# A change to a kernel

A Trainium2 kernel in raw Bass. Each change is traced through the code before it is run; then its result is given, and at the end why.

## The inputs

From the reference program:

~~~python
D_MODEL = 1024
BATCH = 1
SEQ = 1024
DEPTH = 1
CHUNK = 64
EPS = 1e-6
ROPE_THETA = 10000.0
GLA_HEADS = 4
GLA_DK = 64
GLA_DV = 128
GLA_GATE_RANK = 16
GLA_TAU = 16.0
DSA_HEADS = 4
DSA_HEAD_DIM = 128
IDX_HEADS = 4
IDX_DIM = 64
TOPK_MAX = 256
Q_BLOCK = 128
D_FF = 4 * D_MODEL
GLA_QK = GLA_HEADS * GLA_DK
GLA_V = GLA_HEADS * GLA_DV
DSA_Q = DSA_HEADS * DSA_HEAD_DIM
IDX_Q = IDX_HEADS * IDX_DIM
SPLITS = (GLA_QK, GLA_QK, GLA_V, GLA_GATE_RANK, GLA_V, DSA_Q, DSA_HEAD_DIM, DSA_HEAD_DIM, IDX_Q, IDX_DIM, IDX_HEADS)
D_IN = sum(SPLITS)
D_MIX = GLA_V + DSA_Q
kernel_name = 'hymba_gla_dsa_sandwich_block'
_drawn_inputs = setup_inputs
def setup_inputs(seed: int = 0) -> dict:
    key = jax.random.key(seed)
    ks = jax.random.split(key, 16)
    f32 = jnp.float32
    def gain(k, shape):
        return 1.0 + 0.02 * jax.random.normal(k, shape, f32)
    return {
        'x': jax.random.normal(ks[0], (BATCH, SEQ, D_MODEL), f32),
        'norm_mix_pre': gain(ks[1], (DEPTH, D_MODEL)),
        'w_in': jax.random.normal(ks[2], (DEPTH, D_MODEL, D_IN), f32) * D_MODEL ** -0.5,
        'gla_gate_w2': jax.random.normal(ks[3], (DEPTH, GLA_GATE_RANK, GLA_QK), f32) * GLA_GATE_RANK ** -0.5,
        'gla_gate_b': 0.1 * jax.random.normal(ks[4], (DEPTH, GLA_QK), f32),
        'gla_norm_w': gain(ks[5], (DEPTH, GLA_DV)),
        'idx_k_norm_w': gain(ks[6], (DEPTH, IDX_DIM)),
        'idx_k_norm_b': 0.02 * jax.random.normal(ks[7], (DEPTH, IDX_DIM), f32),
        'w_out': jax.random.normal(ks[8], (DEPTH, D_MIX, D_MODEL), f32) * D_MIX ** -0.5,
        'norm_mix_post': gain(ks[9], (DEPTH, D_MODEL)),
        'norm_ffn_pre': gain(ks[10], (DEPTH, D_MODEL)),
        'w_ff1': jax.random.normal(ks[11], (DEPTH, D_MODEL, D_FF), f32) * D_MODEL ** -0.5,
        'w_ff2': jax.random.normal(ks[12], (DEPTH, D_FF, D_MODEL), f32) * D_FF ** -0.5,
        'norm_ffn_post': gain(ks[13], (DEPTH, D_MODEL)),
    }
def setup_inputs(seed=0):
    import zlib
    import numpy as np
    out = dict(_drawn_inputs(seed))
    spreads = {}
    factors = {'gla_norm_w': 3.386,
     'idx_k_norm_w': 200.0,
     'idx_k_norm_b': 200.0,
     'norm_mix_post': 10.294,
     'norm_ffn_pre': 43.38,
     'norm_ffn_post': 54.207}
    for name, (base, spread) in spreads.items():
        noise = np.random.default_rng([zlib.crc32(name.encode()), seed]).standard_normal(out[name].shape)
        drawn = base * np.exp(spread * noise) if base else spread * noise
        out[name] = __import__('jax').numpy.asarray(drawn.astype(out[name].dtype))
    for name, factor in factors.items():
        out[name] = (out[name] * factor).astype(out[name].dtype)
    return out
~~~

## The kernel

This version passes the check below. Parts that the changes do not touch are left out, as marked.

~~~python
from contextlib import ExitStack
import numpy as np
import concourse.bass as bass
from concourse import mybir
F32 = mybir.dt.float32
F32R = mybir.dt.float32r
BF16 = mybir.dt.bfloat16
I32 = mybir.dt.int32
U8 = mybir.dt.uint8
I8 = mybir.dt.int8
ALU = mybir.AluOpType
ACT = mybir.ActivationFunctionType
AX = mybir.AxisListType
P = 128
S = 1024
D = 1024
ST = S // P
KT = D // P
HALF = 512
EPS = 1e-6
CHUNK = 64
GLA_HEADS, GLA_DK, GLA_DV, GATE_RANK, GLA_TAU = 4, 64, 128, 16, 16.0
DSA_HEADS, DSA_DIM = 4, 128
IDX_HEADS, IDX_DIM = 4, 64
TOPK = min(256, S // 4)
D_FF = 4 * D
ROPE_THETA = 10000.0
SPLITS = (256, 256, 512, 16, 512, 512, 128, 128, 256, 64, 4)
(OFF_GQ, OFF_GK, OFF_GV, OFF_GLR, OFF_GR, OFF_DQ, OFF_DK, OFF_DV, OFF_IQ, OFF_IK, OFF_IW) = (
    int(o) for o in np.cumsum((0,) + SPLITS[:-1]))
SMALL = 128 + IDX_DIM + IDX_HEADS
KEY_BITS = 31
MASK = 2.0 ** 100
LOWEST = -3.4028234663852886e38
U_IQ, U_SMALL, U_GLR, U_DQK, U_GR, U_GV, U_GQ, U_GK, U_OUT, U_FFN = (
    0, 2, 4, (5, 6, 11, 12, 13), 7, 14, 18, 20, 22, 30)
RING_A = 6
RING_B = 8
UNITS_PER_GROUP = 8
GV_SLOTS = 3
GROUPS = D_FF // (4 * P)
def rope_rows(dim, heads_per_tile):
    inv = np.power(10000.0, (-np.arange(0, dim, 2, dtype=np.float32) / np.float32(dim)).astype(np.float64)).astype(np.float32)
    ang = (np.arange(S, dtype=np.float32)[:, None] * inv[None, :]).astype(np.float64)
    cos, sin = np.cos(ang).astype(np.float32), np.sin(ang).astype(np.float32)
    cos2 = np.concatenate([cos, cos], 1)
    sin2 = np.concatenate([-sin, sin], 1)
    return (np.ascontiguousarray(np.tile(cos2.T, (heads_per_tile, 1))),
            np.ascontiguousarray(np.tile(sin2.T, (heads_per_tile, 1))), cos2, sin2)
def shape_constants():
    cos_d, sin_d, _, _ = rope_rows(DSA_DIM, 1)
    cos_i, sin_i, cos_k, sin_k = rope_rows(IDX_DIM, 2)
    bit = np.array([2.0 ** (KEY_BITS - 1 - i) for i in range(KEY_BITS)] + [0.0], np.float32)
    return {
        "cos_d": cos_d, "sin_d": sin_d, "cos_i": cos_i, "sin_i": sin_i,
        "cos_k": np.ascontiguousarray(cos_k), "sin_k": np.ascontiguousarray(sin_k),
        "ident": np.eye(P, dtype=np.float32),
        "bit_f": np.ascontiguousarray(np.tile(bit[:KEY_BITS], (P, 1))),
        "bit_next": np.ascontiguousarray(np.tile(bit[1:].astype(np.int32), (P, 1))),
    }
def hybrid_block(nc, t_in, out):
# ... lines 62 to 67 left out
    qk_raw = nc.dram_tensor("qk_raw", (5, P, S), F32, kind="Internal").ap()
    gv_raw = nc.dram_tensor("gv_raw", (S, 512), F32, kind="Internal").ap()
    gr_silu = nc.dram_tensor("gr_silu", (S, 512), F32, kind="Internal").ap()
    x1_d = nc.dram_tensor("x1_d", (S, D), F32, kind="Internal").ap()
    base = ExitStack()
    with base:
        used = set()
        def sb_in(stack):
            def sb(name, shape, dtype=F32):
                assert name not in used
                used.add(name)
                return stack.enter_context(nc.sbuf_tensor(name, shape, dtype))
            return sb
        def sem(name):
            return base.enter_context(nc.semaphore(name))
        sb = sb_in(base)
        ps = base.enter_context(nc.psum_tensor("ps", [P, 8, HALF], F32))
        act_hi = sb("act_hi", [P, KT, S], F32R)
# ... lines 86 to 90 left out
        STAT_A, STAT_R, STAT_M, STAT_X, STAT_F = 0, 8, 16, 24, 32
# ... lines 92 to 111 left out
        decay = sb("decay", [P, 2, 16])
# ... lines 113 to 176 left out
        o_gla = sb("o_gla", [P, 2, HALF])
        gr_ln = o_gla
        gla_junk = sb("gla_junk", [P, 4, P], BF16)
        g_ms = sb("g_ms", [P, 2, 4])
# ... lines 181 to 193 left out
        op.enter_context(nc.sbuf_tensor("ring_a_hold", [P, RING_A * 2048], F32))
# ... lines 195 to 231 left out
        STEPS = [("iq",), ("small",), ("glr",), ("dqk", 0), ("gates",), ("ikt",), ("dqk", 1),
                 ("scores",), ("gr",), ("dqk", 2), ("dqk", 3), ("dqk", 4), ("gv",), ("gq", 0), ("gq", 1),
                 ("gk", 0), ("gk", 1), ("kend",)]
        SO = [0, 128]
# ... lines 236 to 238 left out
        PIECES = [(b, c, min(HALF, (b + 1) * P - c)) for b in range(2, 8) for c in range(0, (b + 1) * P, HALF)]
        def ring(u):
            if u >= U_OUT + 4:
                return wx_hi[:, u - U_OUT - 4, :], wx_lo[:, u - U_OUT - 4, :]
            return ring_hi[:, u % RING_A, :], ring_lo[:, u % RING_A, :]
        def raw_landed(u):
            slot, total = u % 2, 0
            for v in range(slot, u + 1, 2):
                total += 32 if v in (U_SMALL, U_SMALL + 1) else 16
            return slot, total
        raw_sem = [q["raw_loaded0"], q["raw_loaded1"]]
        FFN_RAW_BASE = [raw_landed(U_FFN - 2)[1], raw_landed(U_FFN - 1)[1]]
# ... lines 251 to 256 left out
        def T_UNIT(kind, i=0):
            return U_DQK[i] if kind == "dqk" else {"glr": U_GLR, "gq": U_GQ, "gk": U_GK}[kind] + i
        STORES = 2 * 5 + ST
        PT_JOBS = sum(b + 1 for b in range(ST))
        AUX_BEFORE_SCORES = 4 + 2
        LAST_PROJ_JOB, PROJ_BEFORE_GQ, jobs = {}, None, 0
        FIRST_PROJ_JOB = {}
        for step in STEPS:
            if step[0] == "scores":
                SCORES_JOB = jobs
# ... lines 267 to 270 left out
            elif step[0] in ("glr", "dqk", "gq", "gk"):
                if step == ("gq", 0):
                    PROJ_BEFORE_GQ = jobs
# ... lines 274 to 277 left out
            elif step[0] in ("small", "gv", "gr"):
                if step == ("gr",):
                    GR_JOB = jobs
# ... lines 281 to 284 left out
        HI_AT_JOB = {1: -1}
# ... lines 286 to 290 left out
        def _(sp):
# ... lines 292 to 328 left out
            load_unit(3)
            sp.wait_ge(q["turn_ready"], 2 * ST)
            sp.dma_start(ik_w[:], t_in["idx_k_norm_w"].to_broadcast([P, IDX_DIM])).then_inc(q["tables_i"], 16)
            sp.dma_start(ik_b[:], t_in["idx_k_norm_b"].to_broadcast([P, IDX_DIM])).then_inc(q["tables_i"], 16)
# ... lines 333 to 346 left out
            def load_rope(n):
                rs = [q["rope_in0"], q["rope_in1"]][n % 2]
                cols = slice(n * P, (n + 1) * P)
                sp.dma_start(qk_in[:, n % 2], qk_raw[:, :, cols].rearrange("h p s -> p h s")).then_inc(rs, 16)
                for r in range(2):
                    sp.dma_start(qk_sw[64 * r:64 * r + 64, n % 2],
                                 qk_raw[:, 64 * (1 - r):64 * (1 - r) + 64, cols].rearrange("h p s -> p h s")).then_inc(rs, 16)
                sp.dma_start(cs_d[:, n % 2, 0, :], t_in["cos_d"][:, cols]).then_inc(rs, 16)
                sp.dma_start(cs_d[:, n % 2, 1, :], t_in["sin_d"][:, cols]).then_inc(rs, 16)
            for n in range(ST):
# ... lines 357 to 359 left out
                if n >= 2:
                    sp.wait_ge(q["og_ready"], n - 1)
                sp.dma_start(gr[:, n % 2, :], gr_silu[n * P:(n + 1) * P, :]).then_inc(gr_sem[n % 2], 16)
                if n == 2:
# ... lines 364 to 382 left out
            def load_ffn(g, j):
                sp.wait_ge(q["weights_split"], g * UNITS_PER_GROUP + (U_FFN + j - 1))
                if j < 4:
                    sp.dma_start(raw[:, j % 2, :].rearrange("p (k n) -> p k n", k=KT),
                                 w_ff1_d[:, :, bass.ds(g * HALF + j * P, P)]).then_inc(raw_sem[j % 2], 16)
                else:
                    sp.dma_start(raw[:, j % 2, :],
                                 w_ff2_d[bass.ds(g * HALF + (j - 4) * P, P), :]).then_inc(raw_sem[j % 2], 16)
# ... lines 391 to 417 left out
        def _(pe):
            n_turn = [0]
            n_proj = [0]
            n_aux = [0]
            def turn(src, bank, waits):
                for s_, v_ in waits:
                    pe.wait_ge(s_, v_)
                for i in range(4):
                    m = pe.transpose(ps[:, bank, i * P:(i + 1) * P], src[:, i * P:(i + 1) * P], ident[:])
                m.then_inc(q["turn_ready"], 1)
                n_turn[0] += 1
            pe.wait_ge(q["consts_loaded"], 32)
            def turn_x(s):
                for hh in range(2):
                    j = 2 * s + hh
                    turn(x_nrm[:, s % 4, hh * HALF:(hh + 1) * HALF], j % 4,
                         [(q["xn_ready"], s + 1)] + ([(q["lo_done"], j - 3)] if j >= 4 else []))
            def three(out_ap, a_hi, a_lo, b_hi, b_lo, first, last):
                pe.matmul(out_ap, a_hi, b_hi, start=first, stop=False)
                pe.matmul(out_ap, a_hi, b_lo, start=False, stop=False)
                return pe.matmul(out_ap, a_lo, b_hi, start=False, stop=last)
            def proj_bank():
                j = n_proj[0]
                if j >= 4:
                    pe.wait_ge(q["proj_evac"], j - 3)
                n_proj[0] += 1
                return 4 + j % 4
            def t_tile(u):
                for hh in range(2):
                    t_half(u, hh)
            def t_half(u, hh):
                pe.wait_ge(q["weights_split"], u + 1)
                w_hi, w_lo = (w.rearrange("p (k n) -> p k n", k=KT) for w in ring(u))
                bank = proj_bank()
                sl = slice(hh * HALF, (hh + 1) * HALF)
                for k in range(KT):
                    m = three(ps[:, bank, :], w_hi[:, k, :], w_lo[:, k, :], act_hi[:, k, sl], act_lo[:, k, sl],
                              k == 0, k == KT - 1)
                m.then_inc(q["proj_ready"], 1)
            def natural(u, units, n):
                per = KT // units
                for s in range(ST):
                    bank = proj_bank()
                    for k in range(KT):
                        if s == 0 and k % per == 0:
                            pe.wait_ge(q["weights_split"], u + k // per + 1)
                        w_hi, w_lo = (w[:, 0:per * n].rearrange("p (k n) -> p k n", k=per)[:, k % per, :]
                                      for w in ring(u + k // per))
                        sl = slice(s * P, (s + 1) * P)
                        m = three(ps[:, bank, 0:n], act_hi[:, k, sl], act_lo[:, k, sl], w_hi, w_lo, k == 0, k == KT - 1)
                    m.then_inc(q["proj_ready"], 1)
            def aux_bank(after=4):
                j = n_aux[0]
                if j >= after:
                    pe.wait_ge(q["aux_evac"], j - 3)
                n_aux[0] += 1
                return j % 4
            for half in range(2):
                for s in range(half * ST // 2, (half + 1) * ST // 2):
                    turn_x(s)
                pe.wait_ge(q["lo_done"], (half + 1) * ST)
                for u in (U_IQ, U_IQ + 1):
                    t_half(u, half)
            for step in STEPS:
# ... lines 482 to 486 left out
                elif kind == "small":
                    natural(U_SMALL, 2, SMALL)
                elif kind == "gv":
                    natural(U_GV, 4, HALF)
                elif kind == "gr":
                    natural(U_GR, 4, HALF)
                elif kind == "gates":
                    pe.wait_ge(q["small_loaded"], 80)
                    pe.wait_ge(q["proj_evac"], n_proj[0])
                    for t in range(2):
                        for hh in range(2):
                            bank = aux_bank()
                            pe.matmul(ps[:, bank, :], gate_w2[:, t * P:(t + 1) * P], glr[:, hh * HALF:(hh + 1) * HALF],
                                      start=True, stop=True).then_inc(q["aux_ready"], 1)
                elif kind == "ikt":
                    pe.wait_ge(q["ik_ready"], 1)
                    for hh in range(2):
# ... lines 504 to 507 left out
                        m.then_inc(q["aux_ready"], 1)
                elif kind == "scores":
                    pe.wait_ge(q["ik_ready"], 2)
                    pe.wait_ge(q["aux_evac"], n_aux[0])
                    for b, c, w in PIECES:
                        for h in range(IDX_HEADS):
                            bank = aux_bank()
                            rows = slice(64 * (h % 2), 64 * (h % 2) + 64)
                            pe.matmul(ps[:, bank, 0:w], iq[rows, h // 2, b * P:(b + 1) * P], ik_t[rows, c:c + w],
                                      start=True, stop=True).then_inc(q["aux_ready"], 1)
                elif kind == "kend":
                    pe.wait_ge(q["k_end_ready"], 4)
                    for t in range(2):
# ... lines 521 to 529 left out
            def gla_attn(n):
                pe.wait_ge(q["qbd_ready"], n + 1)
                if n >= 2:
                    pe.wait_ge(q["attn_evac"], n - 1)
                for c in range(2):
                    for t in range(2):
                        cols = slice(n * P + 64 * c, n * P + 64 * c + 64)
                        m = pe.matmul(ps[64 * c:64 * c + 64, n % 2, t * P:(t + 1) * P], k_inv[:, t, cols],
                                      q_bd[:, n % 2, 2 * t:2 * t + 2, 64 * c:64 * c + 64], start=True, stop=True)
                m.then_inc(q["attn_ready"], 1)
            def gla_u(n):
                pe.wait_ge(gv_sem[n % GV_SLOTS], 16 * (n // GV_SLOTS + 1))
                if n >= 1:
                    pe.wait_ge(q["state_ready"], 4 * n)
                for c in range(2):
                    for t in range(2):
                        for hh in range(2):
                            h = 2 * t + hh
                            m = pe.matmul(ps[64 * hh:64 * hh + 64, 2 + c, t * P:(t + 1) * P],
                                          k_nat[64 * c:64 * c + 64, n, h * 64:h * 64 + 64],
                                          gv[64 * c:64 * c + 64, n % GV_SLOTS, h * P:(h + 1) * P], start=True, stop=True)
                m.then_inc(q["u_ready"], 1)
            def gla_o(n):
                if n >= 2:
                    pe.wait_ge(q["og_ready"], n - 1)
                bank = 4 + n % 2
                pe.wait_ge(q["state_ready"], 4 * n + 2)
                for c in range(2):
                    for h in range(4):
                        pe.matmul(ps[64 * c:64 * c + 64, bank, h * P:(h + 1) * P], q_bd[:, n % 2, h, 64 * c:64 * c + 64],
                                  state[:, (2 * n + c) % 4, h // 2, :], start=(h == 0), stop=False, skip_group_check=True)
                pe.wait_ge(q["attn_masked"], n + 1)
                for h in range(4):
                    m = pe.matmul(ps[:, bank, h * P:(h + 1) * P], attn_m[:, n % 2, h, :], gv[:, n % GV_SLOTS, h * P:(h + 1) * P],
                                  start=False, stop=(h == 3), skip_group_check=True)
                m.then_inc(q["o_ready"], 1)
            def gla_turn(n):
                turn(o_gla[:, n % 2, :], 6 + n % 2,
                     [(q["og_ready"], n + 1)] + ([(q["lo_done"], 2 * ST + n - 1)] if n >= 2 else []))
            gla_attn(0)
            gla_u(0)
            for n in range(ST):
                if n + 1 < ST:
                    gla_attn(n + 1)
                if n >= 2:
                    gla_turn(n - 2)
                gla_o(n)
                if n + 1 < ST:
                    gla_u(n + 1)
            gla_turn(ST - 2)
            n_logit = [0]
            n_pt = [0]
            def dsa_logits(b):
                pe.wait_ge(q["roped"], b + 1)
                w = (b + 1) * P
                for h in range(DSA_HEADS):
                    j = n_logit[0]
# ... lines 587 to 594 left out
            def dsa_values(b):
                bank = 6 + b % 2
                if b >= 2:
                    pe.wait_ge(q["lo_done"], 3 * ST + b - 1)
                pe.wait_ge(q["p_norm"], 4 * (b + 1))
                def turn_probs(kt):
                    j = n_pt[0]
                    if j >= 2:
                        pe.wait_ge(q["pt_evac"], j - 1)
                    for h in range(DSA_HEADS):
                        m = pe.transpose(ps[:, 4 + j % 2, h * P:(h + 1) * P], prob[:, b % 2, h, kt * P:(kt + 1) * P], ident[:])
                    m.then_inc(q["pt_ready"], 1)
                    n_pt[0] += 1
# ... lines 608 to 618 left out
            for b in range(ST):
                if b + 1 < ST:
                    dsa_logits(b + 1)
                if b == 0:
                    pe.wait_ge(q["lo_done"], 3 * ST)
                dsa_values(b)
            pe.wait_ge(q["lo_done"], 4 * ST)
            pe.wait_ge(q["masked"], n_logit[0])
            def turn_x1(s):
                for hh in range(2):
                    i = 2 * s + hh
                    turn(x1n[:, s % 2, hh * HALF:(hh + 1) * HALF], 4 + i % 4,
                         [(q["x1_norm"], s + 1)] + ([(q["lo_done"], 4 * ST + i - 3)] if i >= 4 else []))
# ... lines 632 to 646 left out
            def s1_job(g, i, j, hh, first):
                w_hi, w_lo = (r[:, j, :].rearrange("p (k n) -> p k n", k=KT) for r in (ff_hi, ff_lo))
                if hh == 0:
                    pe.wait_ge(q["weights_split"], g * UNITS_PER_GROUP + (U_FFN + j + 1))
                if not first or i >= 4:
                    pe.wait_ge(q["h_relu"], g * 8 + (i - 3))
                sl = slice(hh * HALF, (hh + 1) * HALF)
                for k in range(KT):
                    m = three(ps[:, i % 4, :], w_hi[:, k, :], w_lo[:, k, :], act_hi[:, k, sl], act_lo[:, k, sl],
                              k == 0, k == KT - 1)
                m.then_inc(q["s1_ready"], 1)
            def ffn_group(g, first):
# ... lines 659 to 662 left out
                else:
                    for j in range(4):
                        pe.wait_ge(q["out_evac"], 2 * ST - 3 + j)
                        if j == 0:
                            pe.wait_ge(q["lo_done"], 5 * ST)
                        s1_job(0, j, j, 0, True)
                        if j == 1:
                            turn_x1(ST - 2)
                    turn_x1(ST - 1)
                    pe.wait_ge(q["lo_done"], 6 * ST)
                    for j in range(4):
                        s1_job(0, 4 + j, j, 1, True)
                for s in range(ST):
                    for dh in range(2):
# ... lines 677 to 679 left out
                        for k in range(4):
                            if i == 0:
                                pe.wait_ge(q["weights_split"], g * UNITS_PER_GROUP + (U_FFN + 4 + k + 1))
                                pe.wait_ge(q["h_lo_done"], g * 8 + (k + 1 if first else 2 * k + 1))
                            if i == 8 and k == (0 if first else 3):
                                pe.wait_ge(q["h_lo_done"], g * 8 + 8)
# ... lines 686 to 693 left out
        def _(act):
# ... lines 695 to 697 left out
            def link(ins):
                act_seq[0] += 1
                ins.then_inc(q["act_chain"], 1)
                act.wait_ge(q["act_chain"], act_seq[0])
            def sum_squares(out_junk, src, dst, scale=1.0):
                return act.activation(out_junk, src, ACT.Square, scale=scale, accum_out=dst)
            def hi_of(dst, bank, ready, value):
                act.wait_ge(ready, value)
                act.activation(dst, ps[:, bank, :].rearrange("p (k n) -> p k n", k=4), ACT.Copy).then_inc(q["hi_done"], 1)
            def w_hi(u):
                slot, landed = raw_landed(u)
                act.wait_ge(raw_sem[slot], landed)
                if RING_A <= u < U_OUT + 4:
                    act.wait_ge(q["proj_ready"], LAST_PROJ_JOB[u - RING_A])
                w = 4 * SMALL if u in (U_SMALL, U_SMALL + 1) else 1024
                act.copy(ring(u)[0][:, 0:w], raw[:, slot, 0:w]).then_inc(q["w_hi"], 1)
            def x_hi(j):
                s, hh = j // 2, j % 2
                hi_of(act_hi[:, 4 * hh:4 * hh + 4, s * P:(s + 1) * P], j % 4, q["turn_ready"], j + 1)
# ... lines 717 to 743 left out
            def store(dram):
                k = n["store"]
                bank = proj_next()
                if k >= 2:
                    act.wait_ge(stage_sem[k % 2], 16 * (k // 2))
                act.copy(stage[:, k % 2, :], ps[:, bank, :]).then_inc(q["proj_evac"], 1)
                act.wait_ge(q["proj_evac"], n["proj"])
                act.dma_start(dram, stage[:, k % 2, :]).then_inc(stage_sem[k % 2], 16)
                n["store"] += 1
            def count_scores():
                act.wait_ge(q["key_ready"], n["count"] + 1)
                for i in range(2):
                    c = act.activation(sign_junk[:, i, :], scores[:, SO[6 + i]:SO[6 + i] + S], ACT.Sign,
                                       bias=key[:, 4 + i:5 + i].bitcast(F32), scale=-1.0, accum_out=count[:, 4 + i:5 + i])
                c.then_inc(q["counted_act"], 1)
                n["count"] += 1
            def aux_next():
                act.wait_ge(q["aux_ready"], n["aux"] + 1)
                bank = n["aux"] % 4
                n["aux"] += 1
                return bank
            def gla_q(b):
                if b >= 2:
                    act.wait_ge(q["o_ready"], b - 1)
                for r in range(2):
                    rows = slice(64 * r, 64 * r + 64)
                    i = act.copy(q_bd[rows, b % 2].rearrange("p (t h) i -> p t h i", t=2)[:, :, r, :],
                                 q_dec[rows, :, b * P:(b + 1) * P])
                i.then_inc(q["qbd_ready"], 1)
            for step in STEPS:
# ... lines 774 to 796 left out
                    def silu_exp(s):
                        act.wait_ge(q["silu_sum"], s + 1)
                        r = gr_relu[:, s % 2, :]
                        act.activation(r, r, ACT.Exp, scale=-1.0).then_inc(q["silu_exp"], 1)
                    def silu_store(s):
                        act.wait_ge(q["silu_ready"], s + 1)
                        act.dma_start(gr_silu[s * P:(s + 1) * P, :], gr_in[:, s % 2, :]).then_inc(silu_out[s % 2], 16)
# ... lines 804 to 819 left out
                elif kind == "gates":
                    act.wait_ge(q["pool_init"], 1)
                    for t in range(2):
                        for hh in range(2):
# ... lines 824 to 832 left out
                            act.activation(gl, gl, ACT.Ln, bias=1.0).then_inc(q["gate_parts"], 1)
                elif kind == "ikt":
                    for hh in range(2):
                        bank = aux_next()
                        act.copy(ik_t[:, hh * HALF:(hh + 1) * HALF], ps[:, bank, :]).then_inc(q["aux_evac"], 1)
                elif kind == "scores":
                    act.wait_ge(q["cum_ready"], 2)
                    for b, c, w in PIECES:
                        for h in range(IDX_HEADS):
# ... lines 842 to 846 left out
                            n["relu"] += 1
                elif kind in ("gq", "gk"):
                    if kind == "gq" and step[1] == 0:
                        act.wait_ge(q["score_done"], 4 * len(PIECES))
# ... lines 851 to 855 left out
                        last = cum[:].rearrange("p t (c i) -> p t c i", i=CHUNK)[:, :, :, CHUNK - 1]
                        act.activation(decay[:], last, ACT.Exp, scale=-1.0 / GLA_TAU).then_inc(q["gate_exp"], 1)
                    for hh in range(2):
                        i = 4 * (kind == "gk") + 2 * step[1] + hh
                        bank = proj_next()
                        if i >= 2:
                            act.wait_ge(q["kq_pool"], i - 1)
                        else:
                            act.wait_ge(stage_sem[i], 16 * STORES // 2)
                        act.activation(stage[:, i % 2, :], ps[:, bank, :], ACT.Copy,
                                       scale=GLA_DK ** -0.5 if kind == "gq" else 1.0).then_inc(q["proj_evac"], 1)
                elif kind == "kend":
                    act.wait_ge(q["pool_init"], 3)
                    act.wait_ge(q["kq_pool"], 4)
# ... lines 870 to 874 left out
                            act.copy(k_nat[:, 4 * hh:4 * hh + 4, t * P:(t + 1) * P],
                                     ps[:, bank, :].rearrange("p (s n) -> p s n", s=4)).then_inc(q["aux_evac"], 1)
            def gla_front(b):
                act.wait_ge(q["attn_ready"], b + 1)
                if b >= 2:
                    act.wait_ge(q["o_ready"], b - 1)
                bank = ps[:, b % 2, 0:256].rearrange("p (h i) -> p h i", h=4)
                for c in range(2):
                    r = slice(64 * c, 64 * c + 64)
                    i = act.copy(attn_m[r, b % 2, :, r], bank[r])
                i.then_inc(q["attn_evac"], 1)
            def gla_squares(b):
                act.wait_ge(q["o_ready"], b + 1)
                if b >= 1:
                    act.wait_ge(q["g_sq"], b)
                if b >= 2:
                    act.wait_ge(q["og_ready"], b - 1)
                for h in range(4):
                    i = sum_squares(gla_junk[:, h, :], ps[:, 4 + b % 2, h * P:(h + 1) * P], g_ms[:, b % 2, h:h + 1])
                i.then_inc(q["g_sq"], 1)
            def gla_hi(b):
                hi_of(act_hi[:, 0:4, b * P:(b + 1) * P], 6 + b % 2, q["turn_ready"], 2 * ST + b + 1)
            gla_front(0)
            while n["count"] <= KEY_BITS:
                count_scores()
            for b in range(ST):
                if b + 1 < ST:
                    gla_front(b + 1)
                if b + 2 < ST:
                    gla_q(b + 2)
                gla_squares(b)
                if b >= 2:
                    gla_hi(b - 2)
                if b < 4:
                    w_hi(U_OUT + b)
            gla_hi(ST - 2)
            gla_hi(ST - 1)
            n_exp, n_pt = [0], [0]
            def dsa_exp(b, heads):
                w = (b + 1) * P
                for h in heads:
                    act.wait_ge(q["masked"], n_exp[0] + 1)
                    row = prob[:, b % 2, h, 0:w]
                    act.activation(row, row, ACT.Exp, bias=p_bias[:, b, h:h + 1], scale=DSA_DIM ** -0.5,
                                   accum_out=p_sum[:, b, h:h + 1]).then_inc(q["exp_done"], 1)
                    n_exp[0] += 1
            def probs_out(tiles):
                for _ in range(tiles):
                    j = n_pt[0]
                    act.wait_ge(q["pt_ready"], j + 1)
                    act.copy(prob_t[:, j % 3, :], ps[:, 4 + j % 2, :]).then_inc(q["pt_evac"], 1)
                    n_pt[0] += 1
            dsa_exp(0, range(DSA_HEADS))
            for b in range(ST):
# ... lines 929 to 933 left out
                probs_out(b)
                hi_of(act_hi[:, 4:8, b * P:(b + 1) * P], 6 + b % 2, q["dsa_out"], b + 1)
            def out_copy(j):
                dh, s = j // ST, j % ST
                act.wait_ge(q["out_ready"], j + 1)
                act.copy(mixed[:, s, dh * HALF:(dh + 1) * HALF], ps[:, j % 4, :]).then_inc(q["out_evac"], 1)
            act.wait_ge(q["dsa_out"], ST)
            act.wait_ge(q["lo_done"], 4 * ST)
            for s in range(ST):
                if s < 4:
                    w_hi(U_OUT + 4 + s)
                out_copy(s)
            def x1_squares(s):
                act.wait_ge(q["x1_ready"], s + 1)
                act.dma_start(x1_d[s * P:(s + 1) * P, :], x1[:, s % 2, :]).then_inc(x1_out[s % 2], 16)
                act.wait_ge(q["stats_done"], ST + 2 * s + 2 if s < ST - 1 else 3 * ST - 1)
                sum_squares(sq_junk[:], x1[:, s % 2, :], stat[:, STAT_X + s:STAT_X + s + 1],
                            D ** -0.5).then_inc(q["stats_done"], 1)
            def x1_hi(s):
                for hh in range(2):
                    hi_of(act_hi[:, 4 * hh:4 * hh + 4, s * P:(s + 1) * P], 4 + (2 * s + hh) % 4, q["turn_ready"],
                          3 * ST + 2 * s + hh + 1)
            def ff_w_hi(g, j):
                act.wait_ge(raw_sem[j % 2], g * 64 + (FFN_RAW_BASE[j % 2] + 16 * (j // 2 + 1)))
                act.copy(ff_hi[:, j, :], raw[:, j % 2, :]).then_inc(q["w_hi"], 1)
            for s in range(ST + 2):
                if s < ST:
                    out_copy(ST + s)
                    act.wait_ge(q["out_evac"], ST + s + 1)
                    if s:
                        act.wait_ge(q["stats_done"], ST + 2 * s - (s > 1) if s > 1 else ST + 1)
                    sum_squares(sq_junk[:], mixed[:, s, :], stat[:, STAT_M + s:STAT_M + s + 1],
                                D ** -0.5).then_inc(q["stats_done"], 1)
# ... lines 967 to 999 left out
        def _(pool):
            seq = [0]
            def link(ins):
                seq[0] += 1
                ins.then_inc(q["pool_chain"], 1)
                pool.wait_ge(q["pool_chain"], seq[0])
            def rsqrt(dst, src, width=1):
                link(pool.tensor_scalar(src, src, EPS, None, ALU.add))
                return pool.tensor_tensor(dst, src, half_neg[:, 0:width], ALU.pow)
            def split(u):
                slot = u % 2
                pool.wait_ge(q["w_hi"], u + 1)
                w = 4 * SMALL if u in (U_SMALL, U_SMALL + 1) else 1024
                hi, lo = ring(u)
                pool.tensor_tensor(lo[:, 0:w], raw[:, slot, 0:w], hi[:, 0:w].bitcast(F32), ALU.subtract).then_inc(q["weights_split"], 1)
            def split_due(u, job):
                while u < U_OUT and HI_AT_JOB[u] <= job:
                    split(u)
                    u += 1
                return u
# ... lines 1020 to 1030 left out
            for u in range(2, 4):
                split(u)
            pool.wait_ge(q["turn_ready"], 2 * ST)
            link(pool.memset(restart[:], 1.0))
            pool.memset(restart[:].rearrange("p (c i) -> p c i", i=CHUNK)[:, :, 0:1], 0.0).then_inc(q["pool_init"], 1)
# ... lines 1036 to 1076 left out
            def rope(b):
                pool.wait_ge([q["rope_in0"], q["rope_in1"]][b % 2], 80 * (b // 2 + 1))
                cs = [cs_d[:, b % 2, i, :].rearrange("p (o s) -> p o s", o=1).to_broadcast([P, 5, P]) for i in range(2)]
                a, c = qk_in[:, b % 2], qk_sw[:, b % 2]
                pool.tensor_tensor(a, a, cs[0], ALU.mult)
                link(pool.tensor_tensor(c, c, cs[1], ALU.mult))
                link(pool.tensor_tensor(a, a, c, ALU.add))
                pool.tensor_copy(k_t[:, b * P:(b + 1) * P], a[:, 4, :]).then_inc(q["roped"], 1)
            def gla_mask(b):
                pool.wait_ge(q["attn_evac"], b + 1)
                pool.affine_select(out=attn_m[:, b % 2], in_=attn_m[:, b % 2], compare_op=ALU.is_ge, fill=0.0, base=0,
                                   pattern=[[0, 4], [1, P]], channel_multiplier=-1).then_inc(q["attn_masked"], 1)
# ... lines 1089 to 1104 left out
            def split_ffn(g, j):
                pool.wait_ge(q["w_hi"], g * UNITS_PER_GROUP + (U_FFN + j + 1))
                pool.tensor_tensor(ff_lo[:, j, :], raw[:, j % 2, :], ff_hi[:, j, :].bitcast(F32),
                                   ALU.subtract).then_inc(q["weights_split"], 1)
            for s in range(ST + 1):
# ... lines 1110 to 1112 left out
                if s >= 1:
                    pool.wait_ge(q["stats_done"], ST + 2 * s + 1 if s < ST else 3 * ST)
                    rsqrt(stat[:, STAT_X + s - 1:STAT_X + s], stat[:, STAT_X + s - 1:STAT_X + s]).then_inc(q["rstd_ready"], 1)
                if 1 <= s <= 4:
# ... lines 1117 to 1126 left out
        def _(dve):
            seq = [0]
            n_lo = [0]
            def link(ins):
                seq[0] += 1
                ins.then_inc(q["dve_chain"], 1)
                dve.wait_ge(q["dve_chain"], seq[0])
            def lo_of(k0, b, bank):
                dve.wait_ge(q["hi_done"], n_lo[0] + 1)
                sl = slice(b * P, (b + 1) * P)
                dve.tensor_tensor(act_lo[:, k0:k0 + 4, sl], ps[:, bank, :].rearrange("p (k n) -> p k n", k=4),
                                  act_hi[:, k0:k0 + 4, sl].bitcast(F32), ALU.subtract).then_inc(q["lo_done"], 1)
                n_lo[0] += 1
            dve.wait_ge(q["consts_loaded"], 32)
            def x_lo(s):
                for hh in range(2):
                    lo_of(4 * hh, s, (2 * s + hh) % 4)
            for s in range(ST + 1):
                if s < ST:
                    dve.wait_ge(q["rstd_ready"], s + 1)
                    if s >= 4:
                        dve.wait_ge(q["turn_ready"], 2 * (s - 3))
                    dve.scalar_tensor_tensor(out=x_nrm[:, s % 4, :], in0=x_in[:, s % 3, :],
                                             scalar=stat[:, STAT_R + s:STAT_R + s + 1], in1=w_pre[:],
# ... lines 1151 to 1158 left out
            def per_row(i):
                return ik_stat[:, i, :].rearrange("p (s o) -> p s o", o=1).to_broadcast([P, ST, IDX_DIM])
            def per_col(w):
                return w[:].rearrange("p (o d) -> p o d", o=1).to_broadcast([P, ST, IDX_DIM])
# ... lines 1163 to 1212 left out
            def count_dve():
                for b in range(2, 6):
                    thr = key[:, b - 2:b - 1].bitcast(F32)
                    w = (b + 1) * P
                    i = dve.tensor_scalar(junk8[:, SO[b] - SO[2]:SO[b] - SO[2] + w], scores[:, SO[b]:SO[b] + w], thr, None, ALU.is_ge, ALU.add,
                                          accum_out=count[:, b - 2:b - 1])
                return i
            def search_step(i, bit, flip):
                count_dve().then_inc(q["counted"], 1)
                dve.wait_ge(q["counted"], i + 1)
                dve.tensor_scalar(reject[:, 0:4], count[:, 0:4], float(TOPK), bit, ALU.is_lt, ALU.mult)
                dve.wait_ge(q["counted_act"], i + 1)
                dve.tensor_scalar(reject[:, 4:6], count[:, 4:6], float(S - 2 * TOPK), bit, ALU.is_gt,
                                  ALU.mult).then_inc(q["rejected"], 1)
                dve.wait_ge(q["rejected"], i + 1)
                flip().then_inc(q["key_ready"], 1)
                dve.wait_ge(q["key_ready"], i + 2)
# ... lines 1230 to 1236 left out
            def mask_views(b):
                w = (b + 1) * P
                return (w, scores[:, SO[b]:SO[b] + w], key[:, b - 2:b - 1].bitcast(F32), mask_ties[:, 0:w],
                        mask_run[:, 0:w])
            def mask_threshold(b):
                w, sc, thr, ties, run = mask_views(b)
                dve.memset(run, -LOWEST)
                link(dve.tensor_scalar(ties.bitcast(I32), sc, thr, None, ALU.is_gt, ALU.add, accum_out=count[:, b - 2:b - 1]))
                link(dve.copy_predicated(run, ties.bitcast(I32), sc))
                link(dve.tensor_reduce(above[:, b - 6:b - 5], run, AX.X, ALU.min))
                link(dve.tensor_scalar(short[:, b - 6:b - 5], count[:, b - 2:b - 1], float(TOPK), None, ALU.is_ge))
                link(dve.copy_predicated(key[:, b - 2:b - 1], short[:, b - 6:b - 5], above[:, b - 6:b - 5].bitcast(I32)))
            def mask_rank(b):
                w, sc, thr, ties, run = mask_views(b)
                link(dve.tensor_scalar(ties, sc, thr, -MASK, ALU.is_equal, ALU.mult))
                dve.tensor_scalar(sc, sc, thr, None, ALU.is_lt, ALU.add, accum_out=count[:, b - 2:b - 1])
                link(dve.tensor_tensor_scan(run, ties, ties, 0.0, ALU.add, ALU.min))
            def mask_write(b):
                w, sc, thr, ties, run = mask_views(b)
                rank = need[:, b - 2:b - 1]
                link(dve.tensor_scalar(rank, count[:, b - 2:b - 1], float(w - TOPK), MASK, ALU.subtract, ALU.mult))
                link(dve.tensor_tensor(rank, run[:, w - 1:w], rank, ALU.subtract))
                link(dve.scalar_tensor_tensor(out=ties, in0=run, scalar=rank, in1=ties, op0=ALU.is_lt, op1=ALU.mult))
                dve.scalar_tensor_tensor(out=sc, in0=sc, scalar=-MASK, in1=ties, op0=ALU.mult,
                                         op1=ALU.add).then_inc(q["mask_ready"], 1)
                dve.wait_ge(q["mask_ready"], b - 1)
            def gla_states(b):
                dve.wait_ge(q["u_ready"], b + 1)
                for c in range(2):
                    m = 2 * b + c
                    if m >= 1:
                        dve.wait_ge(q["state_ready"], 2 * m)
                    if m >= 3 and c == 1:
                        dve.wait_ge(q["o_ready"], (m - 3) // 2 + 1)
                    for t in range(2):
                        dve.scalar_tensor_tensor(out=state[:, (m + 1) % 4, t, :], in0=state[:, m % 4, t, :],
                                                 scalar=decay[:, t, m:m + 1], in1=ps[:, 2 + c, t * P:(t + 1) * P],
                                                 op0=ALU.mult, op1=ALU.add).then_inc(q["state_ready"], 1)
            def gla_out(b):
                dve.wait_ge(q["g_rstd"], b + 1)
                dve.wait_ge(gr_sem[b % 2], 16 * (b // 2 + 1))
                if b >= 2:
                    dve.wait_ge(q["turn_ready"], 2 * ST + b - 1)
                for h in range(4):
                    hs = slice(h * P, (h + 1) * P)
                    i = dve.scalar_tensor_tensor(out=o_gla[:, b % 2, hs], in0=ps[:, 4 + b % 2, hs],
                                                 scalar=g_ms[:, b % 2, h:h + 1], in1=gr[:, b % 2, hs],
                                                 op0=ALU.mult, op1=ALU.mult)
                i.then_inc(q["og_ready"], 1)
            dve.wait_ge(q["gate_exp"], 7)
            link(dve.memset(state[:, 0], 0.0))
            gla_states(0)
            for b in range(ST):
                if b + 1 < ST:
                    gla_states(b + 1)
                if b == 0:
                    for o in silu_out:
                        dve.wait_ge(o, 16 * ST // 2)
                    mask_rank(2)
                    mask_write(2)
                elif b == 1:
                    mask_rank(4)
                elif b == 2:
                    mask_rank(5)
                elif b == 3:
                    mask_threshold(6)
                elif b == 4:
                    mask_write(6)
                elif b == 5:
                    mask_rank(7)
                gla_out(b)
                if b >= 2:
                    lo_of(0, b - 2, 6 + b % 2)
                if b == 0:
                    mask_rank(3)
                    mask_write(3)
                elif b == 1:
                    mask_write(4)
                elif b == 2:
                    mask_write(5)
                elif b == 3:
                    mask_rank(6)
                elif b == 4:
                    mask_threshold(7)
                elif b == 5:
                    mask_write(7)
            n_log = [0]
            def dsa_mask(b):
                w = (b + 1) * P
                for h in range(DSA_HEADS):
                    j = n_log[0]
                    dve.wait_ge(q["logit_ready"], j + 1)
                    if b >= 2 and h == 0:
                        dve.wait_ge(q["dsa_out"], b - 1)
                    bank = 2 * (j % 2)
                    src = ps[:, bank:bank + 2, :].rearrange("p a b -> p (a b)")[:, 0:w]
                    link(dve.tensor_tensor_reduce(prob[:, b % 2, h, 0:w], src, scores[:, SO[b]:SO[b] + w], 1.0, LOWEST,
                                                  ALU.add, ALU.max, p_max[:, b, h:h + 1]))
                    dve.tensor_scalar(p_bias[:, b, h:h + 1], p_max[:, b, h:h + 1], -(DSA_DIM ** -0.5), None,
                                      ALU.mult).then_inc(q["masked"], 1)
                    n_log[0] += 1
            def dsa_norm(b):
                w = (b + 1) * P
                for h in range(DSA_HEADS):
                    dve.wait_ge(q["exp_done"], 4 * b + h + 1)
                    link(dve.reciprocal(p_inv[:, b, h:h + 1], p_sum[:, b, h:h + 1]))
                    row = prob[:, b % 2, h, 0:w]
                    dve.tensor_scalar(row, row, p_inv[:, b, h:h + 1], None, ALU.mult).then_inc(q["p_norm"], 1)
            lo_of(0, ST - 2, 6 + (ST - 2) % 2)
            dsa_mask(0)
            lo_of(0, ST - 1, 6 + (ST - 1) % 2)
            dsa_norm(0)
            for b in range(ST):
                if b + 1 < ST:
                    dsa_mask(b + 1)
                    dsa_norm(b + 1)
                lo_of(4, b, 6 + b % 2)
            dve.wait_ge(q["consts2"], 32)
            def post(s):
                dve.wait_ge(q["rstd_ready"], ST + 2 * s + (s == 0))
                m = mixed[:, s, :]
                link(dve.scalar_tensor_tensor(out=m, in0=m, scalar=stat[:, STAT_M + s:STAT_M + s + 1], in1=w_post[:],
                                              op0=ALU.mult, op1=ALU.mult))
                dve.wait_ge([q["x_res0"], q["x_res1"]][s % 2], 16 * (s // 2 + 1))
                if s >= 2:
                    dve.wait_ge(q["x1_norm"], s - 1)
                    dve.wait_ge(x1_out[s % 2], 16 * (s // 2))
                dve.tensor_tensor(x1[:, s % 2, :], m, x_res[:, s % 2, :], ALU.add).then_inc(q["x1_ready"], 1)
            def pre_ffn(s):
                dve.wait_ge(q["rstd_ready"], ST + 2 * s + 3 if s < ST - 1 else 3 * ST)
                if s >= 2:
                    dve.wait_ge(q["turn_ready"], 3 * ST + 2 * (s - 1))
                dve.scalar_tensor_tensor(out=x1n[:, s % 2, :], in0=x1[:, s % 2, :], scalar=stat[:, STAT_X + s:STAT_X + s + 1],
                                         in1=w_fpre[:], op0=ALU.mult, op1=ALU.mult).then_inc(q["x1_norm"], 1)
            for s in range(ST + 2):
                if s < ST:
# ... lines 1373 to 1375 left out
                if s >= 2:
                    for hh in range(2):
                        lo_of(4 * hh, s - 2, 4 + (2 * (s - 2) + hh) % 4)
            def lo_sq(g, first=False):
                for i in range(8):
                    j, hh = (i % 4, i // 4) if first else (i // 2, i % 2)
                    dve.wait_ge(q["h_hi_done"], g * 8 + (i + 1))
                    r = h_act[:, i % 2, :]
                    dst = (slice(None), j, slice(hh * HALF, (hh + 1) * HALF))
                    dve.tensor_tensor(r, r, r, ALU.mult).then_inc(q["raw_sq"], 1)
                    dve.wait_ge(q["raw_sq"], g * 8 + (i + 1))
                    dve.tensor_tensor(h_lo[dst], r, h_hi[dst].bitcast(F32), ALU.subtract).then_inc(q["h_lo_done"], 1)
            def add_up(g, i, first):
                s, dh = i // 2, i % 2
                a = acc[:, s, dh * HALF:(dh + 1) * HALF]
                dve.wait_ge(q["s2_ready"], g * 16 + (i + 1))
                if first:
                    dve.tensor_copy(a, ps[:, 4 + i % 4, :]).then_inc(q["acc_done"], 1)
                else:
                    dve.tensor_tensor(a, ps[:, 4 + i % 4, :], a, ALU.add).then_inc(q["acc_done"], 1)
            def group(g, first):
                lo_sq(g, first)
                for i in range(16):
                    add_up(g, i, first)
# ... lines 1400 to 1419 left out
_INS = ["x", "norm_mix_pre", "w_in", "gla_gate_w2", "gla_gate_b", "gla_norm_w", "idx_k_norm_w", "idx_k_norm_b",
        "w_out", "norm_mix_post", "norm_ffn_pre", "w_ff1", "w_ff2", "norm_ffn_post"]
def kernel(**inputs):
# ... lines 1423 to 1428 left out
    for name, a in [(n, inputs[n]) for n in _INS] + list(shape_constants().items()):
        a = _np.ascontiguousarray(a)
        arrays[f"in_{name}_dram"] = a
        t_in[name] = nc.dram_tensor(f"in_{name}_dram", a.shape, _mybir.dt.from_np(a.dtype), kind="ExternalInput").ap()
    out = nc.dram_tensor("out_0_dram", (1, S, D), _mybir.dt.from_np(_np.dtype("float32")), kind="ExternalOutput").ap()
# ... lines 1434 to 1437 left out
~~~

## The check

Each version is built for the chip and then run in the instruction-level simulator with its race detector on. The run must end, and the outputs must be finite and agree with the reference within bounds. A version can fail by a data race, a semaphore race, a deadlock, NaN or inf, wrong values, a read of memory that it has not written, or a refusal by the build. The simulator fills memory that was never written with NaN and refuses most reads of bytes that still belong to an earlier tile.

## Change 1, to the kernel above

~~~diff
--- before.py
+++ after.py
@@ -545,14 +545,14 @@
                     for t in range(2):
                         for hh in range(2):
                             h = 2 * t + hh
-                            m = pe.matmul(ps[64 * hh:64 * hh + 64, 2 + c, t * P:(t + 1) * P],
+                            m = pe.matmul(ps[64 * hh:64 * hh + 64, 2, (2 * c + t) * P:(2 * c + t + 1) * P],
                                           k_nat[64 * c:64 * c + 64, n, h * 64:h * 64 + 64],
                                           gv[64 * c:64 * c + 64, n % GV_SLOTS, h * P:(h + 1) * P], start=True, stop=True)
                 m.then_inc(q["u_ready"], 1)
             def gla_o(n):
-                if n >= 2:
-                    pe.wait_ge(q["og_ready"], n - 1)
-                bank = 4 + n % 2
+                if n >= 3:
+                    pe.wait_ge(q["og_ready"], n - 2)
+                bank = 3 + n % 3
                 pe.wait_ge(q["state_ready"], 4 * n + 2)
                 for c in range(2):
                     for h in range(4):
@@ -890,7 +890,7 @@
                 if b >= 2:
                     act.wait_ge(q["og_ready"], b - 1)
                 for h in range(4):
-                    i = sum_squares(gla_junk[:, h, :], ps[:, 4 + b % 2, h * P:(h + 1) * P], g_ms[:, b % 2, h:h + 1])
+                    i = sum_squares(gla_junk[:, h, :], ps[:, 3 + b % 3, h * P:(h + 1) * P], g_ms[:, b % 2, h:h + 1])
                 i.then_inc(q["g_sq"], 1)
             def gla_hi(b):
                 hi_of(act_hi[:, 0:4, b * P:(b + 1) * P], 6 + b % 2, q["turn_ready"], 2 * ST + b + 1)
@@ -1270,7 +1270,7 @@
                         dve.wait_ge(q["o_ready"], (m - 3) // 2 + 1)
                     for t in range(2):
                         dve.scalar_tensor_tensor(out=state[:, (m + 1) % 4, t, :], in0=state[:, m % 4, t, :],
-                                                 scalar=decay[:, t, m:m + 1], in1=ps[:, 2 + c, t * P:(t + 1) * P],
+                                                 scalar=decay[:, t, m:m + 1], in1=ps[:, 2, (2 * c + t) * P:(2 * c + t + 1) * P],
                                                  op0=ALU.mult, op1=ALU.add).then_inc(q["state_ready"], 1)
             def gla_out(b):
                 dve.wait_ge(q["g_rstd"], b + 1)
@@ -1279,7 +1279,7 @@
                     dve.wait_ge(q["turn_ready"], 2 * ST + b - 1)
                 for h in range(4):
                     hs = slice(h * P, (h + 1) * P)
-                    i = dve.scalar_tensor_tensor(out=o_gla[:, b % 2, hs], in0=ps[:, 4 + b % 2, hs],
+                    i = dve.scalar_tensor_tensor(out=o_gla[:, b % 2, hs], in0=ps[:, 3 + b % 3, hs],
                                                  scalar=g_ms[:, b % 2, h:h + 1], in1=gr[:, b % 2, hs],
                                                  op0=ALU.mult, op1=ALU.mult)
                 i.then_inc(q["og_ready"], 1)
@@ -1301,9 +1301,9 @@
                 elif b == 3:
                     mask_threshold(6)
                 elif b == 4:
+                    mask_rank(6)
+                elif b == 5:
                     mask_write(6)
-                elif b == 5:
-                    mask_rank(7)
                 gla_out(b)
                 if b >= 2:
                     lo_of(0, b - 2, 6 + b % 2)
@@ -1314,12 +1314,6 @@
                     mask_write(4)
                 elif b == 2:
                     mask_write(5)
-                elif b == 3:
-                    mask_rank(6)
-                elif b == 4:
-                    mask_threshold(7)
-                elif b == 5:
-                    mask_write(7)
             n_log = [0]
             def dsa_mask(b):
                 w = (b + 1) * P
@@ -1351,6 +1345,8 @@
                     dsa_mask(b + 1)
                     dsa_norm(b + 1)
                 lo_of(4, b, 6 + b % 2)
+                if 2 <= b < 5:
+                    (mask_threshold, mask_rank, mask_write)[b - 2](7)
             dve.wait_ge(q["consts2"], 32)
             def post(s):
                 dve.wait_ge(q["rstd_ready"], ST + 2 * s + (s == 0))
~~~

### Trace

1. The hunks in order.
- H1, PE `gla_u`: output moves from bank `2 + c`, columns `t*P`, to bank 2, columns `(2*c+t)*P`.
- H2, PE `gla_o`: bank `4 + n % 2` becomes `3 + n % 3`; wait `og_ready >= n-1` (n>=2) becomes `og_ready >= n-2` (n>=3).
- H3, ACT `gla_squares`: reads bank `3 + b % 3`.
- H4, DVE `gla_states`: reads bank 2 at the new columns.
- H5, DVE `gla_out`: reads bank `3 + b % 3`.
- H6, DVE loop before `gla_out`: b=4 `mask_rank(6)`, b=5 `mask_write(6)`; `mask_rank(7)` goes.
- H7, DVE loop after `gla_out`: `mask_rank(6)`, `mask_threshold(7)`, `mask_write(7)` go.
- H8, DSA loop: threshold, rank, write for block 7 at b=2,3,4. Touches `scores`, `mask_ties`, `mask_run`, `count`, `key`, `mask_ready`.

2. H1/H4 layout. (c,t) = (0,0),(0,1),(1,0),(1,1) give columns 0, 128, 256, 384, ending at 512, inside one bank. Partitions stay `64*hh`. Reader and writer use the same formula. Each matmul has `start=True, stop=True`. The Trainium skill, "PSUM — Partial Sum Buffer", says a first matmul clears the written-bits of its bank and quadrants, not the data. Nothing accumulates here, so earlier columns survive for the DVE.

The c=0 and c=1 matmuls read `k_nat[64*c:...]` and `gv[64*c:...]`, row tiles 0 and 64, and now write the same bank and quadrants. The same page warns that different row tiles must not access one bank at once and that software must synchronise them. Is there a wait between them? None is printed: the eight matmuls run with a single `then_inc` on the last. Previously c chose the bank, which kept them apart. The `scores` step also alternates row tiles and gives each its own `aux_bank()`. This is a new PSUM bank conflict, present from `gla_u(0)` on.

3. Bank 2, PE against DVE. `gla_u(n)` waits `state_ready >= 4n`; `gla_states(n-1)` makes increments up to 4n, each on an instruction that reads bank 2. `gla_states(b)` waits `u_ready >= b+1`, raised by the last matmul. For n=1: 4, n=7: 28. PE and DVE never share bank 2 at once.

4. H2 rotation. n=0..7 gives banks 3,4,5,3,4,5,3,4. `gla_o(3)` reuses bank 3 and waits `og_ready >= 1`, raised by `gla_out(0)`, its last reader. `gla_o(7)` waits 5, from `gla_out(4)` on bank 4. The ACT read in `gla_squares(b)` precedes `gla_out(b)` through `g_sq` and `g_rstd`; the Pool link between them is left out and unchanged. `gla_squares` still waits `og_ready >= b-1` before writing `g_ms[:, b % 2]`. The rotation closes on those waits.

First use of bank 3: `gla_o(0)` replaces `gla_u(0)` as first writer. It comes later on PE than `gla_u(0)`, which wrote bank 3 in the passing code behind the same earlier waits. `gla_o(0)` also waits `state_ready >= 2`. Each c block opens with `start=(h == 0)`, so stale bits in bank 3 are cleared per half.

5. What else did `og_ready >= n-1` order? Only bank reuse on PE. In addition `gla_turn(n-2)` stands directly before `gla_o(n)` and waits `og_ready >= (n-2)+1 = n-1`. The old value is therefore still reached on PE before every `gla_o(n)`, n>=2. No ordering is lost.

6. Handover to DSA. The last GLA uses are `gla_o(6)` in bank 3 (read by `gla_out(6)`) and `gla_o(7)` in bank 4 (read by `gla_out(7)`). PE runs `gla_turn(ST - 2)`, which waits `og_ready >= 7`, so bank 3 is free before any logits. The `dsa_mask` line `bank = 2 * (j % 2)` shows logits in banks 0-3. Bank 2 was last read by `gla_states(7)`, which comes on DVE before `gla_out(6)`; the logits into bank 2 follow `og_ready >= 7`, raised by a later DVE instruction. That was also the order in the passing code. Bank 4 is next written by `turn_probs` (j=0), after `lo_done >= 3*ST` and `p_norm >= 4`; both come after `gla_out(7)` and the turn of block 7, which needs `og_ready >= 8`. `dsa_logits` and `dsa_values` are partly left out. The printed lines show no conflict here.

7. H6/H7 order for block 6. Threshold at b=3, rank at b=4, write at b=5: the order is kept. The scratch `mask_ties`, `mask_run` is shared; between rank(6) and write(6) stand only `gla_out(4)`, `lo_of`, `gla_states(6)`, none touching it. `mask_write(5)` runs at b=2 and ends with `wait_ge(mask_ready, 4)`, before the `memset(run)` of threshold(6). Rank(6) follows the final `link` of threshold(6). Inside rank, the unlinked `is_lt` write of `sc` and `count` is covered by the link on the scan. `mask_ready` increments: writes 2,3,4,5,6,7 give 1..6 against waits b-1 = 1..6. Consistent.

8. H8 timing. `dsa_mask(b+1)` reads `scores[:, SO[b+1]:...]`. `dsa_mask(6)` runs at b=5, long after write(6). `dsa_mask(7)` runs at b=6; write(7) ends at b=4 with `wait_ge(mask_ready, 6)`. The mask is ready in time on the same engine.

Do `mask_ties`, `mask_run`, `key`, `count`, `above`, `short`, `need` still own their bytes during DSA? Their allocation is left out. `prob`, `prob_t`, `k_t` or the rope buffers might share that space through phase scopes, as `gr_ln = o_gla` shows aliasing is used. This cannot be decided from the printed lines. Whether another engine waits on `mask_ready >= 6` is also unseen; no printed line does.

Neighbours: threshold(7) follows `lo_of(4, 2, ...)`, which touches `act_lo` and bank 6. The following `dsa_mask(4)` reads block 4 of `scores`, provided the `SO` ranges are disjoint. The mask functions contain only DVE self-waits, so PE waiting on `masked` or `lo_done` is merely delayed; no cycle arises.

9. Weighing. Steps 3 to 7 close on printed waits. Step 8 leaves an unseen aliasing question, which carries no verdict. Step 2 is the printed fault: row tiles 0 and 64 write bank 2, same quadrants, with no semaphore between matmul (c=0,t=1,hh=1) and the c=1 group. It is met first, at `gla_u(0)`, on every schedule as an unordered pair. The Trainium skill does not say whether the race detector models this pair. The forecast is a PSUM bank conflict reported as a data race.

Verdict before the run: it fails with a data race (chance of passing: 42 in 100).

### Result

The version failed with a data race.

~~~text
PsumBankConflict: PSUM bank conflict (core 0): PE WRITE(ps) and the earlier PE WRITE(ps) both use PSUM bank 2, partitions 0-31, and nothing orders them: the earlier instruction is PE instruction #1291 and engine PE is only synchronized with PE instructions through #1284. PSUM collision: two Tensor Engine matmuls from different row tiles (stationary operands at SBUF partitions 0 and 64, tiling mode 64x64) write the same PSUM bank quadrant (partitions 0-63 and 0-63) without ordering. The PE array runs different row tiles of one tiling mode concurrently; on trn2 this is NRT error 1004 (PSUM_COLLISION) at 4 or more fp32 columns per matmul and silently wrong sums at 1-2 columns.
Prior Instruction I-1821 :  PE Matmult out=[dt.float32@ps_set+1152:[[4096, 64], [1, 128]]] in=[dt.float32@gv_set+256:[[1536, 64], [1, 128]], dt.float32@k_nat_set+128:[[2048, 64], [1, 64]]] start_tensor_calc=True stop_tensor_calc=True tile_size=(64, 64) tile_position=(0, 0) 
Current Instruction I-1823 :  PE Matmult out=[dt.float32@ps_set+1280:[[4096, 64], [1, 128]]] in=[dt.float32@gv_set+98304:[[1536, 64], [1, 128]], dt.float32@k_nat_set+131072:[[2048, 64], [1, 64]]] start_tensor_calc=True stop_tensor_calc=True tile_size=(64, 64) tile_position=(64, 0) 
  Fil
~~~

## Trying a fix

Step 2 found it: outputs `ps_set+1152` (c=0, t=1) and `ps_set+1280` (c=1, t=0) are PE writes from row tiles 0 and 64 into bank 2. The cut message asks for an order; this repair makes c=1 wait for c=0. Only `gla_u` merged such tiles.

~~~diff
--- before.py
+++ after.py
@@ -83,4 +83,5 @@
         sb = sb_in(base)
         ps = base.enter_context(nc.psum_tensor("ps", [P, 8, HALF], F32))
+        u_half = sem("u_half")
         act_hi = sb("act_hi", [P, KT, S], F32R)
         act_lo = sb("act_lo", [P, KT, S], F32R)
@@ -549,4 +550,7 @@
                                           k_nat[64 * c:64 * c + 64, n, h * 64:h * 64 + 64],
                                           gv[64 * c:64 * c + 64, n % GV_SLOTS, h * P:(h + 1) * P], start=True, stop=True)
+                    if c == 0:
+                        m.then_inc(u_half, 1)
+                        pe.wait_ge(u_half, n + 1)
                 m.then_inc(q["u_ready"], 1)
             def gla_o(n):
~~~

The last c=0 matmul raises `u_half` to n+1 and PE waits for it before the c=1 matmuls. The next c=0 group follows `state_ready`, so both directions are ordered, and `u_ready` keeps its counts. The wait depends only on earlier PE work, so it adds no cycle. The new semaphore needs a free slot. The main risk is the moved block 7 mask work, whose scratch may likely share bytes with a later phase. Chance of passing: 77 in 100.

The patched version passed the check.

The run passed: with the `u_half` wait, the check accepts the packed bank 2 together with the three-bank rotation and the moved mask calls; none of these hunks was tested alone, and the patched version was not run on a chip. The patch cures the fault and keeps the whole change. It gives up the overlap of the two row tiles inside `gla_u`. Two increments of `u_ready` per block could carry the same wait, with the counts of its waiters doubled; that form was not run.

## Why change 1 failed

The message and the Trainium skill, "PSUM — Partial Sum Buffer", give the rule: matmuls from different row tiles of one tiling mode must not write one bank and quadrant at once, and software must order them. Disjoint columns do not help. Before the change, bank `2 + c` kept the two row tiles apart without a wait.

A chip would be harmed too: these matmuls write 128 fp32 columns, and that page reports error 1004 from 4 columns up.

The trace in hindsight. Step 2 decided it, and it holds: `c` picks the row tile and no longer picks the bank.

Step 9 says too much where it states that steps 3 to 7 close on printed waits: steps 4 and 6 also rest on left-out lines. Its doubt whether the detector models row tiles is settled: it does.

Steps 4, 6 and 8 left open what rested on left-out lines: the Pool link to `g_rstd`, parts of `dsa_logits` and `dsa_values`, the allocation of the mask scratch, any other engine's wait on `mask_ready >= 6`, and whether the `SO` ranges are disjoint. The patched version keeps the three-bank rotation, the `n - 2` wait and the block-7 mask calls in the DSA loop, and it passed. So the check met no second fault there, although the allocation itself stays unprinted.

To carry over. When matmul outputs from two PSUM banks are packed into one, check whether the index that chose the bank also chooses the start partition of the operands. If it picks different row tiles and the outputs touch a common 32-partition quadrant, two row tiles now share a bank and quadrant. Disjoint columns do not separate them; a wait between the two groups does, and so does a bank for each row tile.
